# A change to a kernel

A Trainium2 kernel in Tile. Each change is traced through the code before it is run; then its result is given, and at the end why.

## The inputs

From the reference program:

~~~python
D_MODEL = 1024
BATCH = 1
SEQ = 256
DEPTH = 2
GRID_W = 64
CTX_LEN = 256
N_MIXERS = 3
N_POOL_LAYERS = len(range(0, DEPTH, N_MIXERS))
N_DIFF_LAYERS = len(range(1, DEPTH, N_MIXERS))
N_NAT_LAYERS = len(range(2, DEPTH, N_MIXERS))
D_FF = ((8 * D_MODEL // 3 + 255) // 256) * 256
N_MOD = 9
POOL_WINDOWS = (2, 4, 8, 16)
POOL_GROUPS = len(POOL_WINDOWS)
POOL_GW = D_MODEL // POOL_GROUPS
DIFF_HEADS = 8
DIFF_HD = D_MODEL // DIFF_HEADS // 2
NAT_HEADS = 16
NAT_HD = D_MODEL // NAT_HEADS
NAT_WIN_ROWS = 8
NAT_WIN_COLS = 16
ROPE_THETA = 10000.0
Q_BLOCK = 128
NORM_EPS = 1e-6
HEAD_DIM = 64
N_A_LAYERS = DEPTH // 2
N_B_LAYERS = DEPTH - N_A_LAYERS
MEM_LEN = 256
MEM_HEADS = 4
MEM_W = MEM_HEADS * HEAD_DIM
RWKV_HEADS = (D_MODEL - MEM_W) // HEAD_DIM
RWKV_W = RWKV_HEADS * HEAD_DIM
DECAY_LORA = 64
AAA_LORA = 64
GATE_LORA = 128
RWKV_SHIFT_W = 3 * RWKV_W + DECAY_LORA + AAA_LORA + GATE_LORA
A_IN_W = RWKV_SHIFT_W + MEM_W
DIL_GROUP_HEADS = 4
BLOCK = 128
def setup_inputs(seed=0):
    out = dict(first_inputs(seed))
    for name, value in second_inputs(seed + 1).items():
        if name != "x":
            out[name + "_2"] = value
    return out
def setup_inputs(seed=0):
    import zlib
    import numpy as np
    out = dict(_drawn_inputs(seed))
    spreads = {}
    factors = {'ffn_pre_norm_2': 4.526,
     'mix_norm_2': 3.098,
     'ffn_post_norm_2': 5.571,
     'mem_norm_2': 8.0,
     'mem_q_norm_2': 8.0,
     'mem_k_norm_2': 8.0,
     'a_w_up_2': 4.593,
     'a_a0_2': 3.288,
     'a_kk_scale_2': 51.008,
     'a_k_a_2': 5.88,
     'a_lnx_g_2': 26.386,
     'a_lnx_b_2': 53.551,
     'b_q_norm_2': 8.0,
     'kv_norm_2': 8.0,
     'kv_k_norm_2': 8.0,
     'rel_bias_2': 12.093}
    for name, (base, spread) in spreads.items():
        noise = np.random.default_rng([zlib.crc32(name.encode()), seed]).standard_normal(out[name].shape)
        drawn = base * np.exp(spread * noise) if base else spread * noise
        out[name] = __import__('jax').numpy.asarray(drawn.astype(out[name].dtype))
    for name, factor in factors.items():
        out[name] = (out[name] * factor).astype(out[name].dtype)
    return out
~~~

## The kernel

This version passes the check below. Parts that the changes do not touch are left out, as marked.

~~~python
import math
from contextlib import ExitStack
import concourse.bass as bass
import concourse.tile as tile
from concourse import mybir
from concourse._compat import with_exitstack
F32 = mybir.dt.float32
F32R = mybir.dt.float32r
I32 = mybir.dt.int32
U8 = mybir.dt.uint8
AF = mybir.ActivationFunctionType
ALU = mybir.AluOpType
AX = mybir.AxisListType
# ... lines 14 to 16 left out
NC = 8
T = 256
# ... lines 19 to 27 left out
class Core:
# ... lines 29 to 35 left out
        self.rawp, self.whp, self.wlp = self.pool("rawp", 2), self.pool("whp", 3), self.pool("wlp", 3)
# ... lines 37 to 41 left out
    def pool(self, name, bufs, ctx=None, **k):
        return (ctx or self.ctx).enter_context(self.tc.tile_pool(name=name, bufs=bufs, **k))
    def stage(self, name, banks, level=2, **bufs):
# ... lines 45 to 48 left out
        sc = self.scopes[level] = ExitStack()
# ... lines 50 to 68 left out
    def load_first(self):
# ... lines 70 to 72 left out
        self.ident = self.cst.tile([128, 128], F32, name="ident")
        nc.sync.dma_start(out=self.ident, in_=self.a["ident"])
    def page(self, dt=F32, name="pg", n=512, role=None):
        role = role or ("g" if n > 272 else "hp")
        return self.pages[role].tile([128, n], dt, tag=role, name=name)
    def bank(self, name, role="s", n=512):
        pool, tag = self.banks[role]
        return pool.tile([128, n], F32, tag=tag, name=name)
    def mm(self, name):
        return self.bank(name, "m")
    def ms(self, name):
        return self.bank(name, "s")
    def sm(self, shape, name="sm", tag=None):
        return self.smp.tile(shape, F32, tag=tag or name, name=name)
    def wblk(self, src, n):
        nc = self.nc
        raw = self.rawp.tile([128, 2048], F32, tag="raw", name="raw")
        nc.sync.dma_start(out=raw[:, :n], in_=src)
        hi = self.whp.tile([128, 2048], F32R, tag="hi", name="whi")
        lo = self.wlp.tile([128, 2048], F32R, tag="lo", name="wlo")
        h = n // 2
        for s in (slice(0, h), slice(h, n)):
            nc.scalar.copy(out=hi[:, s], in_=raw[:, s])
            nc.vector.tensor_sub(lo[:, s], raw[:, s], hi[:, s].bitcast(F32))
        return hi, lo
    def mac3(self, out, wh, wl, xh, xl, start, stop):
        mmul = self.nc.tensor.matmul
        mmul(out, lhsT=wh, rhs=xh, start=start, stop=False)
        mmul(out, lhsT=wh, rhs=xl, start=False, stop=False)
        mmul(out, lhsT=wl, rhs=xh, start=False, stop=stop)
    def split(self, hi, lo, x):
        self.nc.scalar.copy(out=hi, in_=x)
        self.nc.vector.tensor_sub(lo, x, hi.bitcast(F32))
    def scaled_split(self, hi, lo, x, col):
        self.nc.scalar.mul(out=hi, in_=x, mul=col)
# ... lines 108 to 120 left out
    def stats(self, x, bc=True):
        nc = self.nc
        acc = self.page(name="acc", n=256, role="st")
        for k in range(NC):
            if k == 0:
                nc.scalar.square(out=acc, in_=x[k])
            else:
                q = self.page(name="sq", n=256, role="st")
                nc.scalar.square(out=q, in_=x[k])
                nc.vector.tensor_add(acc, acc, q)
        ps = self.ms("ssp")
        for t in range(2):
            nc.tensor.matmul(ps[:, t:t + 1], lhsT=acc[:, t * 128:(t + 1) * 128], rhs=self.ones[:, 0:1], start=True, stop=True)
        v = self.sm([128, 2], "st_v")
        nc.vector.tensor_scalar(out=v, in0=ps[:, 0:2], scalar1=1.0 / D, scalar2=EPS, op0=ALU.mult, op1=ALU.add)
        r = self.sm([128, 2], "st_r")
        self.rsqrt(r, v, 2)
        if not bc:
            return r, None
        dg = self.page(name="dg", n=256, role="st")
        for t in range(2):
            nc.vector.tensor_scalar(out=dg[:, t * 128:(t + 1) * 128], in0=self.ident, scalar1=r[:, t:t + 1], scalar2=None, op0=ALU.mult)
        pb = self.ms("rbp")
        nc.tensor.matmul(pb[:, 0:T], lhsT=self.ones, rhs=dg, start=True, stop=True)
        rb = self.page(name="rb", n=256, role="st")
        nc.scalar.copy(out=rb, in_=pb[:, 0:T])
        return r, rb
    def modulate(self, s, i, rb, A, B, xh, xl, sl=None):
# ... lines 149 to 160 left out
        for g, ps in ((0, pg), (1, pu)):
# ... lines 162 to 167 left out
        nc.scalar.copy(out=gh[:, sl], in_=sg[:, :n])
        nc.vector.tensor_sub(gl[:, sl], sg[:, :n], gh[:, sl].bitcast(F32))
    def ffn_first(self, s, x, w_in, w_out, gm, streams, post, lead=2, tail=2, fill=(), early=0):
# ... lines 171 to 173 left out
        parts = [slice(c, c + T) for c in streams]
# ... lines 175 to 222 left out
    def ada_setup(self):
# ... lines 224 to 226 left out
        self.sc = self.cst.tile([128, NC, 32], F32, name="sc")
# ... lines 228 to 230 left out
    def ada_steps(self, l, r, pools=()):
# ... lines 232 to 234 left out
        def step(k):
# ... lines 236 to 241 left out
                nc.tensor.matmul(box["ps"][32 * j:32 * j + 32, :], lhsT=self.sc[:, k, :], rhs=raw[:, j * 512:(j + 1) * 512],
                                 start=k == 0, stop=k == NC - 1, tile_position=(0, 32 * j))
            if k == NC - 1:
# ... lines 245 to 247 left out
                pt = self.ms("adt")
# ... lines 249 to 256 left out
    def vec(self, name, i=0, n=1):
        o = VEC[name] + i
        return self.vecs[:, o:o + n]
# ... lines 260 to 297 left out
    def diff_attention(self, s, xh, xl, norm1, wqkv, wo, gate):
# ... lines 299 to 313 left out
        def rope(out, ps):
            x = self.page(name="rx", n=256, role="qt")
            nc.scalar.copy(out=x, in_=ps)
            pr = self.mm("prot")
# ... lines 318 to 322 left out
        def fm(ps, w, e, sl):
            for k in range(NC):
                c = slice(k * 256 + e * 128, k * 256 + e * 128 + 128)
                self.mac3(ps, w[0][:, c], w[1][:, c], xh[k][:, sl], xl[k][:, sl], k == 0, k == NC - 1)
        def tm(ps, w, t):
# ... lines 328 to 332 left out
        for b in range(4):
            q, kt, v = {}, {}, {}
            wk = self.wblk(wqkv[4 + b], 2048)
            wq = self.wblk(wqkv[b], 2048)
# ... lines 337 to 362 left out
            po = self.bank("po", "a")
            l = self.sm([128, 4, 2], "al")
            for e in range(2):
                for t in range(2):
                    n = e * 2 + t
                    mx = self.sm([128, 2], "amx")
                    ex = []
                    for j in range(2):
                        ps = self.bank("psc", "a")
                        pr = slice(64 * j, 64 * j + 64)
# ... lines 373 to 383 left out
                    pt = self.bank("pat", "a")
# ... lines 385 to 406 left out
            pt = self.bank("pot", "a")
# ... lines 408 to 421 left out
    def first_block(self, s, loads):
# ... lines 423 to 444 left out
        def parts():
            return [self.page(F32R, "xh", role="x") for _ in range(NC)], [self.page(F32R, "xl", role="x") for _ in range(NC)]
        def post(i):
            st[i] = self.stats([t[i] for t in s])
        for l in range(2):
# ... lines 450 to 470 left out
            else:
# ... lines 472 to 478 left out
                x = parts()
                self.ffn_first(s, (mod_norm(1, 2, 6, x, "A12"), *x), w_in(1, 1), w_out(1, 1), (1, 8), (0,), post)
        for k in range(NC):
            nc.vector.scalar_tensor_tensor(out=s[k][0], in0=s[k][0], scalar=self.vec("final_g", k), in1=st[0][1], op0=ALU.mult, op1=ALU.mult)
    def gained(self, s, gain, role="x"):
        out = []
        for k in range(NC):
            p = self.page(F32R, "xg", role=role)
            self.scaled_split(p[:, 0:T], p[:, T:2 * T], s[k], gain(k))
            out.append((p[:, 0:T], p[:, T:2 * T]))
        return out
    def fm(self, ps, w, e, x, n=NC, wc=256):
        for k in range(n):
            c = slice(k * wc + e * 128, k * wc + e * 128 + 128)
            self.mac3(ps, w[0][:, c], w[1][:, c], *x[k], k == 0, k == n - 1)
    def tm(self, ps, w, t, x):
        for k in range(NC):
            c = slice(k * 256, k * 256 + 256)
            xt = [q[:, t * 128:t * 128 + 128] for q in x[k]]
            self.mac3(ps, *xt, w[0][:, c], w[1][:, c], k == 0, k == NC - 1)
    def ffn_second(self, s, gain, w_in, w_out, before=None):
        nc = self.nc
        x = self.gained(s, gain)
        rb = self.stats(s)[1]
        g = []
        for j in range(2 * HALF):
            w = self.wblk(w_in[j], 2048)
            pg, pu = self.mm("pg_"), self.bank("pu_", "f")
            self.fm(pg[:, :T], w, 0, x)
            self.fm(pu[:, :T], w, 1, x)
            m, mu = self.page(name="sg", n=256), self.page(name="su", n=256)
            nc.vector.tensor_tensor(out=m, in0=pg[:, :T], in1=rb, op=ALU.mult)
            nc.scalar.activation(out=m, in_=m, func=AF.Silu)
            nc.vector.tensor_tensor(out=mu, in0=pu[:, :T], in1=rb, op=ALU.mult)
            nc.vector.tensor_tensor(out=m, in0=m, in1=mu, op=ALU.mult)
            p = self.page(F32R, "g2")
            g.append((p[:, 0:T], p[:, T:2 * T]))
            self.split(*g[j], m)
        for d in range(NC):
            ps = self.bank("py", "f")
            for half in range(2):
                w = self.wblk(w_out[half * NC + d], HALF * 128)
                for k in range(HALF):
                    c = slice(k * 128, k * 128 + 128)
                    self.mac3(ps[:, :T], w[0][:, c], w[1][:, c], *g[half * HALF + k], half == 0 and k == 0, half == 1 and k == HALF - 1)
            nc.vector.scalar_tensor_tensor(out=s[d], in0=ps[:, :T], scalar=0.5, in1=s[d], op0=ALU.mult, op1=ALU.add)
    def head_kv(self, x, r, w, nb, role, tmp=None, bank="s"):
        nc = self.nc
        ks, vs = [], []
        for b in range(2 * nb):
            wb = w[b] if isinstance(w, list) else self.wblk(w[b], 2048)
            ps = self.mm("pkv")
            for t in range(2):
                self.tm(ps[:, t * T:t * T + T], wb, t, x)
            o = self.page(name="kvv", role=role if b >= nb else tmp)
            for t in range(2):
                nc.scalar.mul(out=o[:, t * T:t * T + T], in_=ps[:, t * T:t * T + T], mul=r[:, t:t + 1])
            if b >= nb:
                vs.append(o)
# ... lines 538 to 540 left out
            ss = self.sm([128, 8], "kss")
            nc.vector.reduce_sum(ss, sq.rearrange("p (h d) -> p h d", d=64), axis=AX.X)
            nc.vector.tensor_scalar(out=ss, in0=ss, scalar1=1.0 / 64, scalar2=EPS, op0=ALU.mult, op1=ALU.add)
            self.rsqrt(ss, ss, 8, "rh")
            nc.vector.tensor_tensor(out=o.rearrange("p (h d) -> p h d", d=64), in0=o.rearrange("p (h d) -> p h d", d=64),
                                    in1=ss.rearrange("p (h o) -> p h o", o=1).to_broadcast([128, 8, 64]), op=ALU.mult)
            pt = self.bank("pkt", bank)
            for e in range(2):
                for t in range(2):
                    nc.tensor.transpose(pt[:, e * T + t * 128:e * T + t * 128 + 128], o[:, t * T + e * 128:t * T + e * 128 + 128], self.ident)
            kt = self.page(name="kvt", role=role)
            nc.scalar.copy(out=kt, in_=pt)
            ks.append(kt)
        return ks, vs
    def query(self, ps, gain, ss, i, role, tmp=None):
        nc = self.nc
        q = self.page(name="qz", n=256, role=role)
        nc.scalar.mul(out=q, in_=ps, mul=gain)
        sq = self.page(name="qs", n=256, role=tmp)
        nc.scalar.square(out=sq, in_=ps)
        for t in range(2):
            nc.tensor.matmul(ss[:, t, 2 * i:2 * i + 2], lhsT=sq[:, t * 128:t * 128 + 128], rhs=self.blk2, start=True, stop=True)
        return q
    def query_scale(self, ss, r, n, name):
        nc = self.nc
        v = self.sm([128, 2, n], name + "v")
        f = v.rearrange("p t n -> p (t n)")
        if r is None:
            nc.vector.tensor_scalar(out=v, in0=ss, scalar1=1.0 / 64, scalar2=EPS, op0=ALU.mult, op1=ALU.add)
            self.rsqrt(f, f, 2 * n, name)
            nc.vector.tensor_scalar(out=f, in0=f, scalar1=0.125, scalar2=None, op0=ALU.mult)
            return v
        rr = self.sm([128, 2], "qrr")
        nc.vector.tensor_tensor(out=rr, in0=r, in1=r, op=ALU.mult)
        for t in range(2):
            nc.vector.tensor_scalar(out=v[:, t, :], in0=ss[:, t, :], scalar1=rr[:, t:t + 1], scalar2=1.0 / 64, op0=ALU.mult, op1=ALU.mult)
        nc.vector.tensor_scalar(out=v, in0=v, scalar1=EPS, scalar2=None, op0=ALU.add)
        self.rsqrt(f, f, 2 * n, name)
# ... lines 579 to 646 stand in the diff
        up = lambda c: lora[c // 4][:, (c % 4) * 128:(c % 4) * 128 + 128]
        wa0 = self.sm([128, 12], "wa0")
        nc.vector.tensor_scalar(out=wa0, in0=self.vec("a_w0", 0, 12), scalar1=0.5, scalar2=None, op0=ALU.mult)
        mu1 = self.sm([128, 20], "mu1")
        nc.vector.tensor_scalar(out=mu1, in0=self.vec("a_shift_mu", 0, 20), scalar1=-1.0, scalar2=1.0, op0=ALU.mult, op1=ALU.add)
        w_in = a["a_w_in"]
        own = lambda name, n: self.pages["bd"].tile([128, n], F32, tag=name, name=name)
        bd = [own(f"bd{t}", 512) for t in "abk"]
        ar = [own(f"ar{z}", 768) for z in range(3)]
        for t in bd:
            nc.gpsimd.memset(t, 0.0)
# ... lines 658 to 672 stand in the diff
        nc.scalar.activation(out=wa[0:64, :], in_=wa[0:64, :], func=AF.Tanh)
        nc.scalar.activation(out=gl, in_=gl, func=AF.Tanh, scale=0.5)
        nc.vector.tensor_scalar(out=gl, in0=gl, scalar1=1.0, scalar2=0.5, op0=ALU.add, op1=ALU.mult)
        raw, y = {}, {}
        def load(q):
            wk = self.wblk(w_in[3 + q], 2048)
            wr = self.wblk(w_in[q], 2048)
            wv = self.wblk(w_in[6 + q], 2048)
            for c in (2 * q, 2 * q + 1):
                raw[c] = shifted(6 + c, wk), shifted(c, wr), shifted(12 + c, wv)
        def pair(c):
            return self.rwkv_pair(c, *raw[c], wa, gl, wa0, up, bd, ar[c % 3], y)
        load(0)
        g = {0: pair(0)}
        next(g[0])
        for c in range(6):
            next(g[c])
            if c % 2 == 0 and c < 4:
                load(c // 2 + 1)
            if c < 5:
                g[c + 1] = pair(c + 1)
# ... lines 694 to 710 stand in the diff
        H = [slice(0, 64), slice(64, 128)]
        E0 = math.exp(-0.5)
        v4 = lambda t: t.rearrange("p (n i) -> p n i", n=4)
        tmp = lambda name, n=256, role="tm": self.page(name=name, n=n, role=role)
        hp = lambda name, role: v4(tmp(name, 256, role))
        wide = lambda name, role: v4(tmp(name, 512, role))
        bc = lambda m, w=64: m.rearrange("p (o i) -> p o i", o=1).to_broadcast([128, 4, w])
        sel = lambda t: (lambda h, n: t[h, n, :])
        tt = nc.vector.tensor_tensor
# ... lines 720 to 723 left out
        nc.scalar.mul(out=kk, in_=k0, mul=self.vec("a_kk_scale", c))
        sq = tmp("ksq")
        nc.scalar.square(out=sq, in_=kk)
        ks = self.ms("ssk")
        for t in range(2):
            mm(ks[:, 2 * t:2 * t + 2], lhsT=sq[:, t * 128:t * 128 + 128], rhs=self.blk2, start=True, stop=True)
        rn = self.sm([128, 4], "krn")
        nc.vector.tensor_scalar(out=rn, in0=ks[:, 0:4], scalar1=1e-24, scalar2=None, op0=ALU.max)
        self.rsqrt(rn, rn, 4, "rk")
        pt = self.ms("rnt")
        for t in range(2):
            nc.tensor.transpose(pt[0:2, t * 128:t * 128 + 128], rn[:, t * 2:t * 2 + 2], self.ident)
        rt = tmp("rnr")
        nc.scalar.copy(out=rt[0:2, :], in_=pt[0:2, 0:T])
        sg = self.page(name="sgm", role="sg")
        for i in range(2):
            pz = self.ms("pz")
            mm(pz[:, 0:T], lhsT=up(c)[H[i], :], rhs=wa[H[i], :], start=True, stop=True)
            nc.scalar.activation(out=sg[:, i * T:i * T + T], in_=pz[:, 0:T], func=AF.Tanh, scale=0.5, bias=wa0[:, 6 * i + c:6 * i + c + 1])
        nc.vector.tensor_scalar(out=sg, in0=sg, scalar1=1.0, scalar2=0.5, op0=ALU.add, op1=ALU.mult)
        cs, aa = sg[:, 0:T], sg[:, T:2 * T]
        nc.vector.tensor_tensor_scan(cs, self.smask, cs, 0.0, ALU.mult, ALU.add)
        P = tmp("P", 260).rearrange("p (n i) -> p n i", n=4)
        nc.scalar.activation(out=P[:, :, 1:65], in_=v4(cs), func=AF.Exp, scale=-E0)
        nc.gpsimd.memset(P[:, :, 0:1], 1.0)
        pinv = hp("pinv", "tm")
        nc.scalar.activation(out=pinv, in_=v4(cs), func=AF.Exp, scale=E0)
        pc = self.sm([128, 4], "pc")
        nc.vector.tensor_copy(pc, P[:, :, 64])
        pb = self.ms("rnb")
        mm(pb[:, 0:T], lhsT=self.hsel[0:2, :], rhs=rt[0:2, :], start=True, stop=True)
        tt(out=kk, in0=kk, in1=pb[:, 0:T], op=ALU.mult)
        al, rh = ar[:, :, 0:64], ar[:, :, 64:128]
        b, k = hp("bb", "tm"), hp("kb", "tm")
# ... lines 758 to 761 left out
        nc.vector.tensor_scalar(out=aa, in0=aa, scalar1=-1.0, scalar2=self.vec("a_k_a", c), op0=ALU.add, op1=ALU.mult)
        stt(out=k0, in0=aa, scalar=1.0, in1=k0, op0=ALU.add, op1=ALU.mult)
        tt(out=k, in0=v4(k0), in1=pinv, op=ALU.mult)
        for t, d in ((al, bdA), (b, bdB), (k, bdK)):
            for i, h in enumerate(H):
                nc.scalar.copy(out=d[h, :, 64 * i:64 * i + 64], in_=t[h])
        def products(name, d):
            ps = self.bank(name, "g", 1024)
            for n in range(4):
                o = (n // 2) * 512 + (n % 2) * 192
                mm(ps[:, o:o + 192], lhsT=d[:, n, :], rhs=ar[:, n, :], start=True, stop=True)
# ... lines 773 to 775 left out
        g4 = lambda i: self.gmask[:, 64 * i:64 * i + 64].rearrange("p (o w i) -> p o w i", o=1, w=1).to_broadcast([128, 2, 2, 64])
        lev = lambda i: self.levels[:, i * 128:i * 128 + 128]
        px = self.bank("pgx", "l")
        for n in range(4):
            mm(px[:, n * 128:n * 128 + 128], lhsT=bdA[:, n, :], rhs=bdB[:, n, :], start=True, stop=True)
        X, TQ, QT = wide("X", "xq"), wide("TQ", "tq"), wide("QT", "xq")
        tt(out=X, in0=v4(px), in1=bc(self.xmask, 128), op=ALU.mult)
        nc.scalar.copy(out=TQ, in_=bc(self.ident, 128))
        nc.scalar.copy(out=QT, in_=bc(self.ident, 128))
        xt, rb, tb = products("pgb", bdB)
        for i, h in enumerate(H):
            nc.vector.copy_predicated(q4(TQ)[h, :, :, 64 * i:64 * i + 64],
                                      lev(0)[h, 64 * i:64 * i + 64].rearrange("p (o w i) -> p o w i", o=1, w=1).to_broadcast([64, 2, 2, 64]), xt[h])
        nc.vector.copy_predicated(QT, bc(lev(6), 128), X)
        n1, bt, m2, n2, kt, vt = (hp(n, "sc") for n in ("n1", "bt", "m2", "n2", "kt", "vt"))
        tt(out=q4(n1), in0=rb, in1=g4(1), op=ALU.mult)
        nc.scalar.copy(out=q4(bt), in_=tb)
# ... lines 793 to 795 left out
        nc.scalar.copy(out=q4(kt), in_=tk)
        pv = self.ms("pgv")
        for n in range(4):
            for h in H:
                mm(pv[h, n * 64:n * 64 + 64], lhsT=v0[h, n * 64:n * 64 + 64], rhs=self.ident[h, h], start=True, stop=True)
        nc.scalar.copy(out=vt, in_=v4(pv[:, 0:T]))
        stt(out=k0, in0=r0, scalar=self.vec("a_r_k", c), in1=k0, op0=ALU.mult, op1=ALU.mult)
        pg = self.ms("pbv")
        mm(pg[:, 0:T], lhsT=self.blk, rhs=k0, start=True, stop=True)
        bv = tmp("bv", 256, "sc")
        tt(out=bv, in0=pg[:, 0:T], in1=v0, op=ALU.mult)
        yield
        for lv in range(1, 6):
            pz = self.bank("pzl", "l")
# ... lines 810 to 824 left out
        pw, py = self.bank("pw", "cw"), self.bank("py", "cy")
# ... lines 826 to 828 left out
        sm = lambda name, n=4: self.sm([128, n], name)
        st = None
        for n in range(4):
# ... lines 832 to 837 left out
            for h in H:
                mm(U(n)[h], lhsT=TT(h, n), rhs=w[h], start=True, stop=True)
            u = self.sm([128, 64], "ru")
            nc.vector.tensor_copy(u, U(n))
            if n < 3:
                for h in H:
                    mm(S(n)[h], lhsT=BT(h, n), rhs=u[h], start=True, stop=False)
                    mm(S(n)[h], lhsT=KT(h, n), rhs=V(h, n), start=False, stop=True)
                ns = self.sm([128, 64], "rs")
                if st is None:
                    nc.vector.tensor_scalar(out=ns, in0=S(n), scalar1=pc[:, n:n + 1], scalar2=None, op0=ALU.mult)
                else:
                    sp = self.sm([128, 64], "rsp")
                    nc.scalar.mul(out=sp, in_=st, mul=pc[:, n:n + 1])
                    stt(out=ns, in0=S(n), scalar=pc[:, n:n + 1], in1=sp, op0=ALU.mult, op1=ALU.add)
            for h in H:
                mm(Y(n)[h], lhsT=N1(h, n), rhs=u[h], start=True, stop=False)
                if st is not None:
                    mm(Y(n)[h], lhsT=R(h, n), rhs=st[h], start=False, stop=False)
                mm(Y(n)[h], lhsT=N2(h, n), rhs=V(h, n), start=False, stop=True)
            nc.scalar.activation(out=yt[:, n], in_=Y(n), func=AF.Identity, accum_out=ysum[:, n:n + 1])
            st = ns
        mean, var = sm("ymn"), sm("yvr")
        nc.vector.tensor_scalar(out=mean, in0=ysum, scalar1=-1.0 / 64, scalar2=None, op0=ALU.mult)
        sq = hp("ysq", "yt")
        for n in range(4):
            nc.scalar.activation(out=sq[:, n], in_=yt[:, n], func=AF.Square, bias=mean[:, n:n + 1], accum_out=var[:, n:n + 1])
        nc.vector.tensor_scalar(out=var, in0=var, scalar1=1.0 / 64, scalar2=LNX_EPS, op0=ALU.mult, op1=ALU.add)
        self.rsqrt(var, var, 4, "rv")
        for n in range(4):
            nc.vector.tensor_scalar(out=yt[:, n], in0=yt[:, n], scalar1=mean[:, n:n + 1], scalar2=var[:, n:n + 1], op0=ALU.add, op1=ALU.mult)
        pf = self.bank("pyf", "cy")
        for n in range(4):
            for h in H:
                mm(pf[h, n * 64:n * 64 + 64], lhsT=yt[h, n, :], rhs=self.ident[h, h], start=True, stop=True)
        mm(pf[:, T:2 * T], lhsT=up(6 + c), rhs=gl, start=True, stop=True)
        o = self.page(name="yo", n=256, role="y")
        nc.scalar.activation(out=o, in_=pf[:, 0:T], func=AF.Identity, scale=self.vec("a_lnx_g", c), bias=self.vec("a_lnx_b", c))
        tt(out=o, in0=o, in1=bv, op=ALU.add)
        tt(out=o, in0=o, in1=pf[:, T:2 * T], op=ALU.mult)
        y[c] = o
    def memory_in(self, l, role="x"):
        nc = self.nc
        ms = [self.page(name="mem") for _ in range(4)]
        for i in range(4):
            nc.sync.dma_start(out=ms[i], in_=self.a["mem"][:, 2 * i:2 * i + 2, :])
        mk = [ms[k // 2][:, (k % 2) * T:(k % 2) * T + T] for k in range(NC)]
        return self.gained(mk, lambda k: self.vec("mem_norm", l * 8 + k), role), self.stats(mk, bc=False)[0]
    def memory_kv(self, l, x, r, tmp=None, bank="s"):
        return self.head_kv(x, r, [self.wblk(self.a["mem_w_kv"][l][b], 2048) for b in range(2)], 1, "mkv", tmp, bank)
    def query_gain(self, q, k, l):
        g = self.sm([128, 1], "qg")
        self.nc.vector.tensor_tensor(out=g, in0=self.vec(q, l), in1=self.vec(k, l), op=ALU.mult)
        return g
    def shared_kv(self, s):
        x = self.gained(s, lambda k: self.vec("kv_norm", k))
        r, _ = self.stats(s, bc=False)
        return self.head_kv(x, r, self.a["kv_w"], 3, "dkv")
    def bias_setup(self):
# ... lines 897 to 899 left out
        rel = self.sm([32, 12], "rel")
# ... lines 901 to 906 left out
        ps = self.ms("pbias")
        nc.tensor.matmul(ps[0:12, 0:384], lhsT=rel, rhs=oh[0:32, 0:384], start=True, stop=True)
        nc.vector.tensor_tensor(out=ok[0:12, 0:L], in0=ps[0:12, 0:L], in1=ok[0:12, 0:L], op=ALU.mult)
        nc.vector.tensor_tensor(out=ok[0:12, 0:L], in0=ok[0:12, 0:L], in1=ng[0:12, 0:L], op=ALU.add)
        self.skew = self.drp.tile([12, 128, L], F32, name="skew")
        nc.sync.dma_start(out=self.skew, in_=ok[0:12, 0:L].rearrange("p (o l) -> p o l", o=1).to_broadcast([12, 128, L]))
    def bias_pages(self):
        flat = self.skew.rearrange("h c l -> (h c l)")
        bt = [self.page(name="bt", n=768, role="bt") for _ in range(4)]
# ... lines 916 to 920 left out
    def dil_mix(self, s, kv, mem, bt, x, r):
        nc, a = self.nc, self.a
        gd = self.query_gain("b_q_norm", "kv_k_norm", 0)
        gm = self.query_gain("mem_q_norm", "mem_k_norm", 1)
        q, sc = {}, {}
        def queries(chunks, gain):
            n = len(chunks)
            v = self.sm([128, 2, 2 * n], f"dqv{chunks[0]}")
            for i, c in enumerate(chunks):
                b, e = divmod(QORDER.index(c), 2)
                ps = self.mm("pbq")
                self.fm(ps[:, :T], wq[b], e, x)
                ss = ps[:, T:T + 4].rearrange("p (t h) -> p t h", t=2)
                q[c] = self.query(ps[:, :T], gain, ss, 0, "q", "qs")
                nc.vector.tensor_copy(v[:, :, 2 * i:2 * i + 2], ss)
            w = self.query_scale(v, r, 2 * n, f"dq{chunks[0]}")
# ... lines 937 to 952 stand in the diff
            for t in range(2):
                n = 128 * (t + 1)
                ps = [self.bank("dps", "d", 1024) for _ in range(2)]
                for g in range(3):
                    for i in range(2):
                        pr = slice(64 * i, 64 * i + 64)
                        nc.tensor.matmul(ps[i][:, g * n:g * n + n], lhsT=q[2 * g + p][pr, t * 128:t * 128 + 128], rhs=kv[0][g][pr, p * T:p * T + n], start=True, stop=True)
                for i in range(2):
                    ex = self.page(name="dx", n=1024, role="dx")
                    for g in range(3):
                        nc.vector.scalar_tensor_tensor(out=ex[:, g * n:g * n + n], in0=ps[i][:, g * n:g * n + n], scalar=sc[2 * g + p][:, t, i:i + 1],
                                                       in1=bt[2 * p + i][:, g * T + T - n:g * T + T], op0=ALU.mult, op1=ALU.add)
                    m1 = self.sm([128, 1], "dm1")
                    nc.vector.reduce_max(m1, ex[:, 0:3 * n], axis=AX.X)
                    nc.vector.tensor_scalar(out=m1, in0=m1, scalar1=-1.0, scalar2=None, op0=ALU.mult)
                    nc.scalar.activation(out=ex[:, 0:3 * n], in_=ex[:, 0:3 * n], func=AF.Exp, bias=m1, accum_out=l[:, 2 * i + t:2 * i + t + 1])
                    et = self.page(name="det", n=1024, role="dt")
                    for c in range(0, 3 * n, 512):
                        e = min(c + 512, 3 * n)
                        pt = self.bank("dpt", "pt")
                        for j in range(c, e, 128):
                            nc.tensor.transpose(pt[:, j - c:j - c + 128], ex[:, j:j + 128], self.ident)
                        nc.scalar.copy(out=et[:, c:e], in_=pt[:, 0:e - c])
                    o = po[:, (2 * i + t) * 64:(2 * i + t) * 64 + 64]
                    for g in (2, 1, 0):
# ... lines 978 to 986 stand in the diff
        dilated(0, y[0])
        queries([1, 3, 5], gd)
        dilated(1, y[1])
        queries([6, 7], gm)
        mkv = self.memory_kv(1, *mem, "kt", "pt")
        wo = [self.wblk(a["b_w_out"][i], 2048) for i in range(2)]
        memory(0, y[2])
        memory(1, y[3])
        for ks in ((0, 1), (2, 3)):
            for d in range(NC):
                w = wo[d // 4]
                ps = self.mm("pwo")
                for k in ks:
# ... lines 1000 to 1010 stand in the diff
                pr = slice(64 * i, 64 * i + 64)
                nc.tensor.matmul(ps[i][:, t * T:t * T + T], lhsT=q[pr, t * 128:t * 128 + 128], rhs=kt[pr, p * T:p * T + T], start=True, stop=True)
        mx = self.sm([128, 4], "mmx")
        for i in range(2):
            nc.vector.reduce_max(mx[:, 2 * i:2 * i + 2], ps[i][:, 0:512].rearrange("p (t k) -> p t k", t=2), axis=AX.X)
# ... lines 1016 to 1036 stand in the diff
            p = [self.page(F32R, "ym", role=role) for _ in range(n)]
            return [(t[:, 0:T], t[:, T:2 * T]) for t in p]
        g = lambda n, l: lambda k: self.vec(n, l * 8 + k)
        pre = lambda l: self.ffn_second(s, g("ffn_pre_norm", l), a["pre_w_in"][l], a["pre_w_out"][l])
        post = lambda l: self.ffn_second(s, g("ffn_post_norm", l), a["post_w_in"][l], a["post_w_out"][l])
        self.stage("2", {}, level=0, x=8, st=5, mkv=2, cs=1, lv=1)
        self.load_consts(2)
        self.stage("ffn3", dict(m=2, s=2, f=4), g=28, hp=6)
# ... lines 1045 to 1052 stand in the diff
        bt = self.bias_pages()
        post(0)
        kv = self.shared_kv(s)
        mem = self.memory_in(1, "mx")
        pre(1)
        x = self.gained(s, lambda k: self.vec("mix_norm", 8 + k))
        r, _ = self.stats(s, bc=False)
        self.stage("mix", dict(d=2, pt=1, po=1), q=8, qs=2, dx=4, dt=2, ao=2, ym=4, kt=2)
        self.dil_mix(s, kv, mem, bt, x, r)
        self.stage("ffn5", dict(s=2, f=4), hp=6, g=24)
        post(1)
VECS = [("norm_g", 48), ("ada_b", 144), ("pool_scale", 8), ("final_g", 8), ("diff_subln_g", 1), ("diff_lam", 4),
        ("ffn_pre_norm", 16), ("mix_norm", 16), ("ffn_post_norm", 16), ("mem_norm", 16), ("kv_norm", 8),
        ("mem_q_norm", 2), ("mem_k_norm", 2), ("b_q_norm", 1), ("kv_k_norm", 1), ("a_shift_mu", 20),
# ... lines 1067 to 1073 left out
def model_kernel(ctx, tc, a, out):
    nc = tc.nc
    with tc.manual_schedule(engines={mybir.EngineType.SP}):
# ... lines 1077 to 1081 left out
        sc = c.pool("sctx", 1, c.scopes[0]).tile([128, NC, T], F32, name="sc")
        s = [(sx[:, k, :], sc[:, k, :]) for k in range(NC)]
        c.first_block(s, [lambda: nc.sync.dma_start(out=sx, in_=a["x"]), lambda: nc.sync.dma_start(out=sc, in_=a["ctx"])])
# ... lines 1085 to 1089 left out
def _layout(i):
    import numpy as np
    def cols(v):
        return np.ascontiguousarray(v.reshape(-1, 128).T)
    def blocks(w, n=256):
        k, m = w.shape
        return np.ascontiguousarray(w.reshape(k // 128, 128, m // n, n).transpose(2, 1, 0, 3).reshape(m // n, 128, -1))
    def pairs(w):
        return np.ascontiguousarray(w.reshape(8, 128, 2, 22, 128).transpose(3, 1, 0, 2, 4).reshape(22, 128, 2048))
    def halves(w):
        return np.ascontiguousarray(w.reshape(2, 11, 128, 8, 128).transpose(0, 3, 2, 1, 4).reshape(16, 128, 1408))
    def fmaj(x):
        return np.ascontiguousarray(x.reshape(256, 8, 128).transpose(2, 1, 0))
    i = {k: np.asarray(v) for k, v in i.items()}
    z64 = np.zeros((64, 4), np.float32)
    dup = lambda v: np.ascontiguousarray(np.concatenate([v, v], axis=-1).reshape(-1, 128).T)
# ... lines 1106 to 1108 left out
    for n in ("ffn_pre_norm", "mix_norm", "ffn_post_norm", "mem_norm", "kv_norm", "a_shift_mu", "a_w0", "a_a0",
              "a_kk_scale", "a_k_a", "a_r_k", "a_lnx_g", "a_lnx_b"):
        v[n] = cols(i[n + "_2"])
    for n in ("mem_q_norm", "mem_k_norm", "b_q_norm", "kv_k_norm"):
        v[n] = dup(i[n + "_2"])
    o = {"vecs": np.ascontiguousarray(np.concatenate([v[n] for n, _ in VECS], axis=1))}
    o["x"], o["ctx"], o["mem"] = fmaj(i["x"]), fmaj(i["ctx"]), fmaj(i["mem_2"])
    o["cc"] = np.ascontiguousarray(np.stack([i["c"].reshape(8, 128), i["c_ctx"].reshape(8, 128)], axis=2).transpose(1, 0, 2))
    o["ada_w"] = np.ascontiguousarray(i["ada_w"])
    o["ffn_w_in"] = np.stack([pairs(w) for w in i["ffn_w_in"].reshape(4, 1024, 5632)])
    o["ffn_w_out"] = np.stack([halves(w) for w in i["ffn_w_out"].reshape(4, 2816, 1024)])
    for n in ("pre", "post"):
        o[n + "_w_in"] = np.stack([pairs(w) for w in i[f"ffn_{n}_w_in_2"]])
        o[n + "_w_out"] = np.stack([halves(w) for w in i[f"ffn_{n}_w_out_2"]])
# ... lines 1123 to 1129 stand in the diff
    o["lora"] = np.ascontiguousarray(np.concatenate([np.concatenate([i["a_w_up_2"][0], i["a_a_up_2"][0]]), i["a_g_up_2"][0]], axis=1))
    o["rel_bias"] = np.ascontiguousarray(i["rel_bias_2"])
    return o
def _constants():
    import numpy as np
    f = np.float32
    o = {}
    c = {}
    o["ident"] = np.eye(128, dtype=f)
    p = np.arange(128)
# ... lines 1140 to 1154 left out
    c["smask"] = np.repeat((t % 64 != 0).astype(f)[None], 128, axis=0)
    s, u = np.arange(64)[:, None], np.arange(64)[None]
    two = lambda m: np.concatenate([m, m]).astype(f)
    c["gmask"] = np.concatenate([two(s < u), two(s <= u)], axis=1)
# ... lines 1159 to 1161 left out
    o["levels"] = np.ascontiguousarray(np.concatenate([m.T for m in low] + low, axis=1).astype(f))
# ... lines 1163 to 1166 left out
    for k, names in CONSTS.items():
        o[f"consts{k}"] = np.ascontiguousarray(np.concatenate([c[n] for n, _ in names], axis=1))
    bands = []
    for w in (2, 4, 8, 16):
        lo, hi = np.clip(t - w // 2, 0, 255), np.clip(t - w // 2 + w - 1, 0, 255)
        m = np.where((t[:, None] >= lo) & (t[:, None] <= hi), f(1) / (hi - lo + 1).astype(f), f(0)) - np.eye(256, dtype=f)
        bands.append(m.reshape(2, 128, 256).transpose(1, 0, 2).reshape(128, 512))
    o["band"] = np.ascontiguousarray(np.concatenate(bands, axis=1).astype(f))
# ... lines 1175 to 1179 left out
    ok = np.stack([(dist >= 0) & (dist % n == 0) & (dist // n <= 128) for n in (1, 4, 16) for _ in range(4)])
# ... lines 1181 to 1183 left out
def kernel(**inputs):
# ... lines 1185 to 1195 left out
    return _np.ascontiguousarray(got.transpose(2, 1, 0).reshape(1, T, D))
~~~

## The check

Each version is built for the chip and then run in the instruction-level simulator with its race detector on. The run must end, and the outputs must be finite and agree with the reference within bounds. A version can fail by a data race, a semaphore race, a deadlock, NaN or inf, wrong values, a read of memory that it has not written, or a refusal by the build. The simulator fills memory that was never written with NaN and refuses most reads of bytes that still belong to an earlier tile. Tile gives a tile its slot at its first write; tiles of one tag take their slots in the order in which the code first writes them, while other ready work may be reordered; a deadlock over slots is found when the kernel is built.

## Change 1, to the kernel above

~~~diff
--- before.py
+++ after.py
@@ -579,68 +579,10 @@
         for t in range(2):
             nc.vector.tensor_scalar(out=v[:, t, :], in0=v[:, t, :], scalar1=r[:, t:t + 1], scalar2=0.125, op0=ALU.mult, op1=ALU.mult)
         return v
-    def attend_out(self, po, l, out, role):
-        nc = self.nc
-        rl = self.sm([128, 8], "rl")
-        nc.vector.reciprocal(rl, l)
-        o = self.page(name="ao", role=role)
-        nc.vector.tensor_tensor(out=o.rearrange("p (h d) -> p h d", d=64), in0=po.rearrange("p (h d) -> p h d", d=64),
-                                in1=rl.rearrange("p (h o) -> p h o", o=1).to_broadcast([128, 8, 64]), op=ALU.mult)
-        pt = self.ms("aot")
-        for e in range(2):
-            for t in range(2):
-                nc.tensor.transpose(pt[:, e * T + t * 128:e * T + t * 128 + 128], o[:, t * T + e * 128:t * T + e * 128 + 128], self.ident)
-        for e in range(2):
-            self.split(*out[e], pt[:, e * T:e * T + T])
-    def mem_attention(self, q, sc, kv, out, role, bank):
-        nc = self.nc
-        kt, v = kv[0][0], kv[1][0]
-        po = self.ms("mpo")
-        l = self.sm([128, 8], "ml")
-        for h in range(4):
-            pr = slice(64 * (h % 2), 64 * (h % 2) + 64)
-            ps = self.bank("mps", bank)
-            for t in range(2):
-                nc.tensor.matmul(ps[:, t * T:t * T + T], lhsT=q[h // 2][pr, t * 128:t * 128 + 128], rhs=kt[pr, (h // 2) * T:(h // 2) * T + T], start=True, stop=True)
-            mx = self.sm([128, 2], "mmx")
-            nc.vector.reduce_max(mx, ps.rearrange("p (t k) -> p t k", t=2), axis=AX.X)
-            nc.vector.scalar_tensor_tensor(out=mx, in0=mx, scalar=-1.0, in1=sc[:, :, h], op0=ALU.mult, op1=ALU.mult)
-            ex = self.page(name="mex", role=role)
-            for t in range(2):
-                nc.scalar.activation(out=ex[:, t * T:t * T + T], in_=ps[:, t * T:t * T + T], func=AF.Exp, bias=mx[:, t:t + 1], scale=sc[:, t, h:h + 1], accum_out=l[:, t * 4 + h:t * 4 + h + 1])
-            pt = self.bank("mpt", bank)
-            for m in range(2):
-                for t in range(2):
-                    nc.tensor.transpose(pt[:, m * T + t * 128:m * T + t * 128 + 128], ex[:, t * T + m * 128:t * T + m * 128 + 128], self.ident)
-            et = self.page(name="met", role=role)
-            nc.scalar.copy(out=et, in_=pt)
-            for t in range(2):
-                o = po[:, (t * 4 + h) * 64:(t * 4 + h) * 64 + 64]
-                for m in range(2):
-                    nc.tensor.matmul(o, lhsT=et[:, m * T + t * 128:m * T + t * 128 + 128], rhs=v[:, m * T + h * 64:m * T + h * 64 + 64], start=m == 0, stop=m == 1)
-        self.attend_out(po, l, out, role)
-    def project_out(self, s, w, y, n):
-        nc = self.nc
-        for b in range(4):
-            wb = self.wblk(w[b], n * 256)
-            for e in range(2):
-                ps = self.mm("pwo")
-                self.fm(ps[:, :T], wb, e, y, n)
-                d = 2 * b + e
-                nc.vector.tensor_tensor(out=s[d], in0=ps[:, :T], in1=s[d], op=ALU.add)
     def rwkv_mix(self, s, kv):
         nc, a = self.nc, self.a
-        def parts(n):
-            p = [self.page(F32R, "ym", role="x") for _ in range(n)]
-            return [(t[:, 0:T], t[:, T:2 * T]) for t in p]
-        rb = self.stats(s)[1]
-        x = []
-        for k in range(NC):
-            h = self.page(name="h", n=256)
-            nc.vector.scalar_tensor_tensor(out=h, in0=s[k], scalar=self.vec("mix_norm", k), in1=rb, op0=ALU.mult, op1=ALU.mult)
-            p = self.page(F32R, "xg", role="x")
-            x.append((p[:, 0:T], p[:, T:2 * T]))
-            self.split(*x[k], h)
+        x = self.gained(s, lambda k: self.vec("mix_norm", k))
+        r, rb = self.stats(s)
         lora = [self.page(name="lora", role="lora") for _ in range(3)]
         for i in range(3):
             nc.sync.dma_start(out=lora[i], in_=a["lora"][:, i * 512:i * 512 + 512])
@@ -658,15 +600,18 @@
         for t in ar:
             nc.gpsimd.tensor_copy(t.rearrange("p (n j) -> p n j", n=4)[:, :, 128:192],
                                   self.eye.rearrange("p (o i) -> p o i", o=1).to_broadcast([128, 4, 64]))
+        lead = ["m", "l", "l", "cw", "cy", "m", "l", "l"]
         def project(c, wb):
-            ps = self.mm("prw")
+            ps = self.bank("prw", lead.pop(0) if lead else "m")
             self.fm(ps[:, :T], wb, c % 2, x)
-            return ps
+            return ps[:, 0:T]
         def shifted(c, wb):
             ps = project(c, wb)
+            p = self.page(name="pr", n=256, role="tm")
+            nc.vector.tensor_tensor(out=p, in0=ps, in1=rb, op=ALU.mult)
             o = self.page(name="pj", n=256, role="pj")
-            nc.scalar.mul(out=o, in_=ps[:, 0:T], mul=mu1[:, c:c + 1])
-            nc.vector.scalar_tensor_tensor(out=o[:, 1:T], in0=ps[:, 0:T - 1], scalar=self.vec("a_shift_mu", c), in1=o[:, 1:T], op0=ALU.mult, op1=ALU.add)
+            nc.scalar.mul(out=o, in_=p, mul=mu1[:, c:c + 1])
+            nc.vector.scalar_tensor_tensor(out=o[:, 1:T], in0=p[:, 0:T - 1], scalar=self.vec("a_shift_mu", c), in1=o[:, 1:T], op0=ALU.mult, op1=ALU.add)
             return o
         wb = self.wblk(w_in[9], 2048)
         wa, gl = shifted(18, wb), shifted(19, wb)
@@ -694,17 +639,32 @@
                 next(g[c + 1])
             next(g[c], None)
         wq = self.wblk(w_in[10], 2048)
+        gain = self.query_gain("mem_q_norm", "mem_k_norm", 0)
         ssq = self.ms("ssq")
         sq3 = ssq[:, 0:8].rearrange("p (t n) -> p t n", t=2)
-        gain = self.query_gain("mem_q_norm", "mem_k_norm", 0)
-        qz = [self.query(project(20 + e, wq)[:, :T], gain, sq3, e, "pj") for e in range(2)]
-        sc = self.query_scale(sq3, None, 4, "mq")
-        ym = parts(2)
-        self.mem_attention(qz, sc, kv, ym, "x", "m")
-        ys = parts(6)
-        for c in range(6):
-            self.split(*ys[c], y[c])
-        return ys + ym
+        qz = [self.query(project(20 + e, wq), gain, sq3, e, "pj") for e in range(2)]
+        sc = self.query_scale(sq3, r, 4, "mq")
+        ys = [self.page(F32R, "ym", role="x") for _ in range(8)]
+        ys = [(t[:, 0:T], t[:, T:2 * T]) for t in ys]
+        for p in range(2):
+            self.mem_pair(p, qz[p], sc[:, :, 2 * p:2 * p + 2], kv, ys[p], ("m", 512), "m", ("g", 1024), ("xq", "z", "tm"))
+        for c in range(4):
+            self.split(*ys[2 + c], y[c])
+        def add(d, w, c0, ks):
+            ps = self.bank("pwo", "l")
+            for i, k in enumerate(ks):
+                c = c0 + i * 256 + (d % 2) * 128
+                self.mac3(ps[:, :T], w[0][:, c:c + 128], w[1][:, c:c + 128], *ys[k], i == 0, k == ks[-1])
+            nc.vector.tensor_tensor(out=s[d], in0=ps[:, :T], in1=s[d], op=ALU.add)
+        for d in range(NC):
+            if d % 2 == 0:
+                w = self.wblk(a["a_w_out_a"][d // 2], 1536)
+            add(d, w, 0, range(6))
+        w = self.wblk(a["a_w_out_b"], 2048)
+        for c in range(4, 6):
+            self.split(*ys[2 + c], y[c])
+        for d in range(NC):
+            add(d, w, d // 2 * 512, range(6, 8))
     def rwkv_pair(self, c, k0, r0, v0, wa, gl, wa0, up, bd, ar, y):
         nc = self.nc
         mm = nc.tensor.matmul
@@ -937,16 +897,6 @@
             for i, c in enumerate(chunks):
                 sc[c] = w[:, :, 2 * i:2 * i + 2]
         wq = [self.wblk(a["b_w_q"][b], 2048) for b in range(4)]
-        def out(p, po, l, y):
-            rl = self.sm([128, 4], "rl")
-            nc.vector.reciprocal(rl, l)
-            o = self.page(name="ao", n=256, role="ao")
-            nc.vector.tensor_tensor(out=o.rearrange("p (t h d) -> p h t d", h=2, d=64), in0=po[:, 0:T].rearrange("p (h t d) -> p h t d", t=2, d=64),
-                                    in1=rl.rearrange("p (h t o) -> p h t o", t=2, o=1).to_broadcast([128, 2, 2, 64]), op=ALU.mult)
-            pt = self.bank("aot", "pt")
-            for t in range(2):
-                nc.tensor.transpose(pt[:, t * 128:t * 128 + 128], o[:, t * 128:t * 128 + 128], self.ident)
-            self.split(*y, pt[:, 0:T])
         def dilated(p, y):
             po = self.bank("dpo", "po")
             l = self.sm([128, 4], "dl")
@@ -978,9 +928,9 @@
                         for m in range(t + 1):
                             nc.tensor.matmul(o, lhsT=et[:, g * n + m * 128:g * n + m * 128 + 128], rhs=kv[1][g][:, m * T + (2 * p + i) * 64:m * T + (2 * p + i) * 64 + 64],
                                              start=m == 0 and g == 2, stop=m == t and g == 0)
-            out(p, po, l, y)
+            self.pair_out(po, l, y, "ao", "pt")
         def memory(p, y):
-            self.mem_pair(p, q[6 + p], sc[6 + p], mkv, ("d", 1024), "pt", "po", ("dx", "dt"), lambda po, l: out(p, po, l, y))
+            self.mem_pair(p, q[6 + p], sc[6 + p], mkv, y, ("d", 1024), "pt", ("po", 512), ("dx", "dt", "ao"), 1024)
         y = [self.page(F32R, "ym", role="ym") for _ in range(4)]
         y = [(t[:, 0:T], t[:, T:2 * T]) for t in y]
         queries([0, 2, 4], gd)
@@ -1000,11 +950,22 @@
                     c = (d // 2 % 2) * 1024 + k * 256 + (d % 2) * 128
                     self.mac3(ps[:, :T], w[0][:, c:c + 128], w[1][:, c:c + 128], *y[k], k == ks[0], k == ks[-1])
                 nc.vector.tensor_tensor(out=s[d], in0=ps[:, :T], in1=s[d], op=ALU.add)
-    def mem_pair(self, p, q, sc, kv, d, pt, po, roles, out):
+    def pair_out(self, po, l, y, role, bank):
+        nc = self.nc
+        rl = self.sm([128, 4], "rl")
+        nc.vector.reciprocal(rl, l)
+        o = self.page(name="ao", n=256, role=role)
+        nc.vector.tensor_tensor(out=o.rearrange("p (t h d) -> p h t d", h=2, d=64), in0=po[:, 0:T].rearrange("p (h t d) -> p h t d", t=2, d=64),
+                                in1=rl.rearrange("p (h t o) -> p h t o", t=2, o=1).to_broadcast([128, 2, 2, 64]), op=ALU.mult)
+        pt = self.bank("aot", bank)
+        for t in range(2):
+            nc.tensor.transpose(pt[:, t * 128:t * 128 + 128], o[:, t * 128:t * 128 + 128], self.ident)
+        self.split(*y, pt[:, 0:T])
+    def mem_pair(self, p, q, sc, kv, y, d, pt, po, roles, n_page=512):
         nc = self.nc
         kt, v = kv[0][0], kv[1][0]
         ps = [self.bank("mps", *d) for _ in range(2)]
-        po = self.bank("mpo", po)
+        po = self.bank("mpo", *po)
         l = self.sm([128, 4], "ml")
         for t in range(2):
             for i in range(2):
@@ -1016,21 +977,21 @@
         m3 = mx.rearrange("p (i t) -> p i t", t=2)
         nc.vector.scalar_tensor_tensor(out=m3, in0=m3, scalar=-1.0, in1=sc.rearrange("p t i -> p i t"), op0=ALU.mult, op1=ALU.mult)
         for i in range(2):
-            ex = self.page(name="mex", n=1024, role=roles[0])
+            ex = self.page(name="mex", n=n_page, role=roles[0])
             for t in range(2):
                 n, c = 2 * i + t, slice(t * T, t * T + T)
                 nc.scalar.activation(out=ex[:, c], in_=ps[i][:, c], func=AF.Exp, bias=mx[:, n:n + 1], scale=sc[:, t, i:i + 1], accum_out=l[:, n:n + 1])
             tp = self.bank("mpt", pt)
             for n in range(4):
                 nc.tensor.transpose(tp[:, n * 128:n * 128 + 128], ex[:, n * 128:n * 128 + 128], self.ident)
-            et = self.page(name="met", n=1024, role=roles[1])
+            et = self.page(name="met", n=n_page, role=roles[1])
             nc.scalar.copy(out=et[:, 0:512], in_=tp)
             for t in range(2):
                 for m in range(2):
                     h = 2 * p + i
                     nc.tensor.matmul(po[:, (2 * i + t) * 64:(2 * i + t) * 64 + 64], lhsT=et[:, (2 * t + m) * 128:(2 * t + m) * 128 + 128],
                                      rhs=v[:, m * T + h * 64:m * T + h * 64 + 64], start=m == 0, stop=m == 1)
-        out(po, l)
+        self.pair_out(po, l, y, roles[2], pt)
     def second_block(self, s):
         a = self.a
         def parts(n, role):
@@ -1045,8 +1006,7 @@
         mkv = self.memory_kv(0, *self.memory_in(0))
         pre(0)
         self.stage("rwkv", dict(m=1, s=1, g=1, l=2, cw=1, cy=1), hp=2, y=6, lora=3, yt=3, sg=1, pj=12, tm=10, tq=3, xq=4, z=2, sc=19, bd=1)
-        y = self.rwkv_mix(s, mkv)
-        self.project_out(s, a["a_w_out"], y, 8)
+        self.rwkv_mix(s, mkv)
         self.stage("dil", dict(m=2), level=1, dkv=6, bt=4, mx=8)
         self.stage("ffn4", dict(s=2, f=4), hp=6, g=24)
         self.bias_setup()
@@ -1123,7 +1083,10 @@
     o["pool_w"] = np.ascontiguousarray(i["pool_w"][0].reshape(4, 2, 128, 256).transpose(2, 0, 1, 3).reshape(128, 2048))
     o["diff_w_qkv"], o["diff_w_o"] = blocks(i["diff_w_qkv"][0]), blocks(i["diff_w_o"][0])
     o["mem_w_kv"] = np.stack([blocks(w) for w in i["mem_w_kv_2"]])
-    o["a_w_in"], o["a_w_out"] = blocks(i["a_w_in_2"][0]), blocks(i["a_w_out_2"][0])
+    o["a_w_in"] = blocks(i["a_w_in_2"][0])
+    wa = blocks(i["a_w_out_2"][0]).reshape(4, 128, 8, 256)
+    o["a_w_out_a"] = np.ascontiguousarray(wa[:, :, (6, 7, 0, 1, 2, 3)].reshape(4, 128, 1536))
+    o["a_w_out_b"] = np.ascontiguousarray(wa[:, :, 4:6].transpose(1, 0, 2, 3).reshape(128, 2048))
     wq = i["b_w_q_2"][0].reshape(1024, 8, 128)
     o["b_w_q"], o["kv_w"] = blocks(np.concatenate([wq[:, c] for c in QORDER], axis=1)), blocks(i["kv_w_2"])
     o["b_w_out"] = np.ascontiguousarray(blocks(i["b_w_out_2"][0]).reshape(2, 2, 128, 1024).transpose(0, 2, 1, 3).reshape(2, 128, 2048))
~~~

### Trace

1. The diff, in order.
 - `attend_out`, `mem_attention`, `project_out` are removed; they used banks `s` and `m` and pages of the caller's role.
 - `rwkv_mix` head: `x` now comes from `gained(s, mix_norm)`, eight F32R pages of role `x`; `r, rb = self.stats(s)` comes after. The `h` pages of role `hp` go.
 - `project`: the PSUM bank comes from the list `lead` (`m`, `l`, `l`, `cw`, `cy`, `m`, `l`, `l`), then `m`. `shifted` gains a page `pr` of role `tm` and a multiply by `rb`.
 - Tail of `rwkv_mix`: `query_scale` gets `r`; eight `ym` pages of role `x`; two `mem_pair` calls on banks `m`, `m`, `g`; `add` on bank `l`; new weights `a_w_out_a`, `a_w_out_b`.
 - `dil_mix`: the local `out` becomes the method `pair_out`; `mem_pair` takes `y`, `po` as a pair, three roles, and a page width.
 - `second_block`: `project_out` is dropped from the caller.
 - `_layout`: `a_w_out` is split and reordered into two arrays.

2. Head of `rwkv_mix`. `gained` allocates eight pages of tag `x` against `x=8` from stage `"2"`. The pages of the preceding `pre(0)` are last read by its `fm` calls, which stand earlier, so their slots come free. `stats` writes `acc`, seven `sq`, `dg` and `rb` in tag `st`, with `st=5`. Only `acc` and then `rb` outlive their neighbours. `rb` now stays live over all `shifted` calls. The printed lines of `rwkv_pair` use `tm`, `sg`, `sc`, `xq`, `tq`, `yt` and `y`, not `st`, so nothing asks for its slot. Closed.

3. Is the normalisation still right when it is delayed? Before, x was s·gain·rb. Now x is s·gain and `nc.vector.tensor_tensor(out=p, in0=ps, in1=rb, op=ALU.mult)` applies the per-token factor in feature-major form, where `rb` is broadcast over partitions. The shift by one token reads `p[:, 0:T - 1]`, already scaled by its own token's factor, so the value is the same. The multiply has one PSUM input (`ps`) and one SBUF input (`rb`), legal for VectorE. For the queries, `query` runs on unscaled `ps`, and `query_scale(sq3, r, 4, "mq")` multiplies the square sums by `rr` = r² and the result by `r` and 0.125. `r` is [128, 2] with tokens on partitions, as are the square sums. Closed.

4. The `lead` list. Calls in order: chunk 18 takes `m`, 19 `l`, 6 `l`, 0 `cw`, 12 `cy`, 7 `m`, 1 `l`, 13 `l`. That empties the list within `load(0)`; later calls take `m`. Each tile in `shifted` is read only by the multiply that follows it, so a second use of `m` or `l` waits for a finite reader. `project` returns `ps[:, 0:T]`, width 256, matching `p`.

5. The `tm` ring of ten. Each `pr` is read by the `scalar.mul` and the `scalar_tensor_tensor` right after. In the main loop `load` is called after `next(g[c])`. Could tm pages of a suspended pair hold slots? The printed tm pages (`ksq`, `rnr`, `P`, `pinv`, `bb`, `kb`) are used in the part before the first `yield`; `bv` has role `sc`. The second suspension point is in left-out lines, so tm use there is not visible. One transient page against ten gives no printed cycle.

6. Bank budget of stage `"rwkv"`: `dict(m=1, s=1, g=1, l=2, cw=1, cy=1)`. `g` is asked for with n=1024 floats, 4096 bytes, two 2 KiB banks. Sum: 1 + 1 + 2 + 2 + 1 + 1 = 8. The Trainium skill's PSUM page gives eight banks per partition, so the counts are slot counts and `m` has exactly one slot. Cross-check: `dict(m=2, s=2, f=4)` sums to 8, and the mix stage `d=2` of 1024 (four banks), `pt`, `po`, plus `m=2` of stage `"dil"`, also to 8.

7. `ssq = self.ms("ssq")` takes the single `s` slot at its first write, in `query`. The two projections use `m`: the first `prw` is read by the ScalarE `mul` and `square`, then released, and the second takes the slot. No other `s` tile is written before `query_scale` reads `sq3`. Closed.

8. First `mem_pair`, p=0, call `self.mem_pair(p, qz[p], sc[:, :, 2 * p:2 * p + 2], kv, ys[p], ("m", 512), "m", ("g", 1024), ("xq", "z", "tm"))`. So d=("m", 512), pt="m", po=("g", 1024). The line `ps = [self.bank("mps", *d) for _ in range(2)]` makes two tiles of tag `m`. Does the pair fit one slot? The writes run `for t in range(2)`, `for i in range(2)`: 
 - t=0, i=0: matmul into `ps[0][:, 0:256]`; `ps[0]` takes the only `m` slot, once the second `prw` is released.
 - t=0, i=1: matmul into `ps[1][:, 0:256]`; this is the first write of `ps[1]` and needs a second `m` slot. 
 - t=1, i=0: matmul into `ps[0][:, 256:512]`, which belongs to `ps[0]`.
 Release of `ps[0]` depends on all its accessors: the t=0 and t=1 matmuls, `reduce_max` over `ps[i][:, 0:512]`, and the two Exp activations for i=0.

9. Can the accessors of `ps[0]` finish first through reordering? The t=1, i=0 matmul depends only on `qz[0]` and `kt`, so it could be moved ahead. `reduce_max` for i=0 writes `mx[:, 0:2]` from `ps[0]` alone. But the Exp for i=0 reads `bias=mx[:, n:n + 1]` after the whole-tile update `out=m3, in0=m3`, a single instruction over all four columns of `mx`. Its columns 2 and 3 come from `reduce_max` of `ps[1]`. So Exp(i=0) needs `m3`, which needs `reduce_max` of `ps[1]`, which needs the matmuls into `ps[1]`, which need the slot of `ps[0]`, which is released only after Exp(i=0). The cycle holds for every ordering.

10. Does the same function close in the other caller? In `dil_mix`, d is ("d", 1024) with `d=2`: two slots for two tiles. `tp` goes to `pt`, `mpo` to `po`, and `pair_out` writes `aot` in `pt` after both `tp` tiles are read. No cycle there; page width 1024 matches `dx`/`dt`. The fault belongs to the rwkv call only.

11. Remaining places. `ys` takes eight `x` slots after the last readers of `x`, the projections of chunks 20 and 21. Order of weights: `ys` is mem pair 0, mem pair 1, y[0]…y[5]; `a_w_out_a` takes chunks (6, 7, 0, 1, 2, 3), matching `ys[0..5]`, with offset i·256 + (d%2)·128 up to 1280+128+128 = 1536. `a_w_out_b` is laid out as (128, 4, 2, 256), and `d // 2 * 512 + i * 256 + (d % 2) * 128` addresses it; the last is 1536+256+128+128 = 2048. `add` closes its group with `k == ks[-1]`: 5 and 7. `y=6` keeps y[4], y[5] until their splits. All agree.

12. Weighing. The arithmetic, the weight reorder and the `lead` banks close. The call in step 8 asks for two simultaneously live tiles from a one-slot tag, and step 9 shows no ordering escapes it. Slots are allotted at build time, so the forecast is a deadlock over the `m` slot reported by the build, before any value is computed.

Verdict before the run: it deadlocks (chance of passing: 3 in 100).

### Result

The version deadlocked.

~~~text
DeadlockException: Deadlock detected!
Tile whi_18844 (needed by I-18846, InstTensorCopy from kernel.py::95) is waiting for a slot of tag 'hi' of pool 'whp' (bufs=3); all of that tag's slots are held by whi_18700, whi_18748, whi_18796.
Tile mps_18593 (needed by I-18597, InstMatmult from kernel.py::973) is waiting for a slot of tag 'm' of pool 'mmrwkv' (bufs=1); all of that tag's slots are held by mps_18592.
If the tiles on a line above must be live at the same time, raise bufs= for their tag or give some of them another tag.
  line 1155, in kernel: with tile.TileContext(nc) as tc:
~~~

## Trying a fix

Steps 8 and 9: `mps_18592` holds the single `m` slot that `mps_18593` needs at I-18597. The `hi` line likely follows: three `a_w_out_a` blocks wait in `add` for `ys[0]`. Eight banks forbid `m=2`; `l` already has two slots of 512, idle here.

~~~diff
--- before.py
+++ after.py
@@ -648,5 +648,5 @@
         ys = [(t[:, 0:T], t[:, T:2 * T]) for t in ys]
         for p in range(2):
-            self.mem_pair(p, qz[p], sc[:, :, 2 * p:2 * p + 2], kv, ys[p], ("m", 512), "m", ("g", 1024), ("xq", "z", "tm"))
+            self.mem_pair(p, qz[p], sc[:, :, 2 * p:2 * p + 2], kv, ys[p], ("l", 512), "m", ("g", 1024), ("xq", "z", "tm"))
         for c in range(4):
             self.split(*ys[2 + c], y[c])
~~~

Both score tiles now fit in `l` and are released after their Exp, before the next pair and then `pwo` ask for it. `m` serves `mpt`, `mpt` and `aot` in turn, each with finite readers; `mpo` keeps `g`. The bank total stays at eight. The remaining risk is a second fault in the reordered weights or in the delayed normalisation, which the build stopped short of testing; both agree in the printed code. Chance of passing: 90 in 100.

The patched version passed the check.

The run confirms that the two score tiles fit the two slots of `l`, and the `hi` wait went with the `m` wait. Calling the three held blocks `a_w_out_a` rests on `add`, with likely said. The patch cures the fault without a new bank; it was not run on a chip. It keeps the whole change, but `pwo` now shares its slots with the scores. Handling one head at a time, each with its own `mx` update, is another place to mend.

## Why change 1 failed

The rule comes from the message: tiles that must be live together need as many slots of their tag. Before the change `mem_attention` took one head at a time and gave each its own `mx`, so the Exp of one `mps` tile never depended on a second one, and a single slot was enough.

On a chip. The build stops while the instructions are being ordered, so no program exists and nothing reaches a chip.

The trace in hindsight. The forecast was right. Step 8 found the second tile and step 9 decided the case, by showing through the shared `m3` update that reordering offers no escape. The recounts hold: 1 + 1 + 2 + 2 + 1 + 1 = 8 banks, eight names in `lead` for eight projections, 1536 and 2048 weight columns. Step 5 rested partly on left-out lines and said so. The trace did not foresee the `hi` line. The patched version, which keeps the delayed `rb` multiply, the `lead` list and the reordered weights, supports the closings of steps 3, 4 and 11.

To carry over. When a helper is reused under another stage, count for each tag the tiles that must be live together against that stage's slots, and look for a dependence, such as a shared update over all columns, that makes the first tile's release wait on the second.
